# A change to a kernel

A Trainium2 kernel in raw Bass. Each change is traced through the code before it is run; then its result is given, and at the end why.

## The inputs

From the reference program:

~~~python
D_MODEL = 1024
BATCH = 1
SEQ = 256
DEPTH = 1
A_HEADS = 8
A_HEAD_DIM = 64
A_WIDTH = A_HEADS * A_HEAD_DIM
MOBA_BLOCK = 256
MOBA_TOPK = 3
MOBA_Q_CHUNK = 32
B_HEADS = 8
B_NOPE = 64
B_ROPE = 32
B_V = 64
B_WIDTH = B_HEADS * B_V
Q_LORA = 256
KV_LORA = 128
MLA_Q_BLOCK = 128
PEER_HEADS = 8
PEER_NKEYS = 128
PEER_EXPERTS = PEER_NKEYS * PEER_NKEYS
PEER_HALF = 128
PEER_QDIM = 2 * PEER_HALF
PEER_TOPK = 16
PEER_TOKEN_CHUNK = 128
ROPE_THETA = 10000.0
RMS_EPS = 1e-6
IN_WIDTHS = (A_WIDTH, A_WIDTH, A_WIDTH, Q_LORA, KV_LORA, B_ROPE, D_MODEL, D_MODEL)
IN_TOTAL = 3 * A_WIDTH + Q_LORA + KV_LORA + B_ROPE + 2 * D_MODEL
DEPTH_2 = 2
PLE_DIM = 256
N_EVEN = (DEPTH_2 + 1) // 2
N_ODD = DEPTH_2 // 2
A_WIDTH_2 = D_MODEL // 2
A_GROUPS = 4
A_GROUP_DIM = A_WIDTH_2 // A_GROUPS
A_CHUNK = 128
B_HEADS_2 = 4
B_HEAD_DIM = (D_MODEL // 2) // B_HEADS_2
B_WIDTH_2 = B_HEADS_2 * B_HEAD_DIM
B_CONV = 4
B_CHUNK = 64
C_HEADS = 8
C_HEAD_DIM = D_MODEL // (2 * C_HEADS)
Q_BLOCK = 128
def setup_inputs(seed=0):
    out = dict(first_inputs(seed))
    for name, value in second_inputs(seed + 1).items():
        if name != "x":
            out[name + "_2"] = value
    return out
def setup_inputs(seed=0):
    import zlib
    import numpy as np
    out = dict(_drawn_inputs(seed))
    spreads = {}
    factors = {'mix_norm_g': 7.725,
     'q_norm_g': 8.0,
     'kv_norm_g': 8.0,
     'ffn_norm_g': 26.08,
     'gmlp_v_gain_2': 3.643,
     'gdn_a_log_2': 3.092,
     'attn_q_gain_2': 2.991,
     'attn_k_gain_2': 3.301,
     'diff_lambda_2': 5.582,
     'ln_ple_2': 5.002}
    for name, (base, spread) in spreads.items():
        noise = np.random.default_rng([zlib.crc32(name.encode()), seed]).standard_normal(out[name].shape)
        drawn = base * np.exp(spread * noise) if base else spread * noise
        out[name] = __import__('jax').numpy.asarray(drawn.astype(out[name].dtype))
    for name, factor in factors.items():
        out[name] = (out[name] * factor).astype(out[name].dtype)
    return out
~~~

## The kernel

This version passes the check below. Parts that the changes do not touch are left out, as marked.

~~~python
from contextlib import ExitStack
import math
import numpy as np
import concourse.bass as bass
from concourse import mybir
F32 = mybir.dt.float32
F32R = mybir.dt.float32r
BF16 = mybir.dt.bfloat16
U32 = mybir.dt.uint32
I32 = mybir.dt.int32
ACT = mybir.ActivationFunctionType
ALU = mybir.AluOpType
AX_X = mybir.AxisListType.X
P = 128
SEQ, D = 256, 1024
NT = SEQ // P
# ... lines 17 to 25 left out
PE_H, NKEYS, TOPK = 8, 128, 16
# ... lines 27 to 35 left out
AHEAD = 3
# ... lines 37 to 54 left out
def chunk_plan():
    plan, first = [], {}
    def rows(name, src, blocks, c0, width):
        first[name] = len(plan)
        plan.extend((src, "row", k, c0, width) for k in blocks)
    def cols(name, src, blocks):
        first[name] = len(plan)
# ... lines 62 to 78 left out
    for layer in range(2):
# ... lines 80 to 83 left out
        first[f"mlp{layer}"] = len(plan)
        for f in range(D_FF // P + 1):
            if f < D_FF // P:
                plan.append((f"w_mlp1_{layer}", "col", f, 0, D))
# ... lines 88 to 90 left out
        rows(f"gate{layer}", f"w_gate_{layer}", range(KD), 0, D)
    return plan, first
PLAN, FIRST = chunk_plan()
GROUPS = ["qk", "vc", "ga", "gb", "qup", "kvup", "br_a", "br_b", "wout", "v", "zba", "uv", "out_e",
# ... lines 95 to 100 stand in the diff
LOOPS.update({FIRST[f"mlp{n}"] + MLP_SKIP: MLP_ROUNDS for n in range(2)})
SOLVE = [
    ("a", "kbT", "kT", -1), ("aT", "kT", "kbT", -1),
    ("N2", "N1T", "N1", 1), ("N2T", "N1", "N1T", 1),
# ... lines 105 to 122 left out
    for name, count in signals:
# ... lines 124 to 153 left out
def program(nc, ins, out):
    ctx = ExitStack()
    with ctx:
        base = -(-nc.sbuf_base // 32) * 32
        def at(name, offset, shape, dtype=F32):
            return nc.alloc_sbuf_tensor_at(name, shape, dtype, offset=base + offset)
        sems = {}
        def sem(name):
            name = SHARED.get(name, (name, 0))[0]
            if name not in sems:
                sems[name] = ctx.enter_context(nc.semaphore(name))
            return sems[name]
        def upto(name, value):
            return value + SHARED.get(name, (name, 0))[1]
        KB = 1024
        BIG, HT, MISC = 48 * KB, 176 * KB, 192 * KB
        w_raw = at("w_raw", 0, [P, RING, 1024])
        w_hi = at("w_hi", 16 * KB, [P, RING, 1024], F32R)
        w_lo = at("w_lo", 32 * KB, [P, RING, 1024], F32R)
        hT_hi = at("hT_hi", HT, [P, KD, SEQ], F32R)
        hT_lo = at("hT_lo", HT + 8 * KB, [P, KD, SEQ], F32R)
        misc_at = [MISC]
        def small(name, shape, dtype=F32):
            size = (2 if dtype == BF16 else 4) * int(np.prod(shape[1:]))
            t = at(name, misc_at[0], shape, dtype)
            misc_at[0] += -(-size // 32) * 32
            return t
        ident = small("ident", [P, P])
# ... lines 182 to 196 stand in the diff
        masks = at("masks", GT_AT, [P, 6, P])
        ones = at("ones", HOT2 + 3 * KB + KB // 2, [P, P])
        dist = at("dist", IS1, [P, 3 * P])
        ss = small("ss", [P, 2, 2])
        ms = small("ms", [P, 2])
        rstd = small("rstd", [P, 2])
        minus_half = small("minus_half", [P, 16])
        gsum = small("gsum", [P, 8])
        gvar = small("gvar", [P, 8])
        kdf = small("kdf", [P, 8])
        epsc = small("epsc", [P, 1])
        rows_f = small("rows_f", [P, N_FREQ])
        pos_i = small("pos_i", [P, 2], I32)
        pos_f = small("pos_f", [P, 2])
# ... lines 211 to 250 left out
        act_e = big("act_e", 0, [P, NKEYS, SEQ])
# ... lines 252 to 255 left out
        tk_v = big("tk_v", 105, [P, NT, 16, TOPK])
        tk_i = big("tk_i", 107, [P, NT, 16, TOPK], U32)
        tk_if = big("tk_if", 109, [P, NT, 16, TOPK])
        tk_bv = big("tk_bv", 111, [P, NT, PE_H, TOPK])
# ... lines 260 to 263 left out
        tk_sel = big("tk_sel", 118, [P, 2, NT, PE_H, TOPK])
        tk_e = big("tk_e", 96, [P, PE_H, TOPK, TOPK])
        W_hi = at("W_hi", HT, [P, 4, SEQ], F32R)
        W_lo = at("W_lo", HT + 12 * KB, [P, 4, SEQ], F32R)
# ... lines 268 to 327 left out
        x_dram = ins["x"].rearrange("(t p) d -> p t d", p=P)
        out_dram = out.rearrange("(t p) d -> p t d", p=P)
        x_spill = nc.dram_tensor("x_spill", [P, NT * D], F32).ap()
        acc = [ctx.enter_context(nc.psum_tensor(f"acc{i}", [P, 512], F32)) for i in range(4)]
# ... lines 332 to 337 stand in the diff
            if kind == "col":
                return ins[name][b]
            return ins[name][b * P:(b + 1) * P, c0:c0 + width]
        def splits_of(j):
# ... lines 342 to 355 left out
        def acc_full(eng, g, bank):
            if bank < 3:
                eng.wait_ge(sem("acc_full"), 3 * GROUPS.index(g) + bank + 1)
            else:
                used(eng, last_of[g])
        def used(eng, j, i=0):
            eng.wait_ge(sem(f"used{j % RING}"), upto(f"used{j % RING}", j // RING + i + 1))
        @block.sync
        def _(sp):
            sp.dma_start(X[:, 0, :], x_dram[:, 0, :]).then_inc(sem("x0_in"), 16)
            sp.dma_start(cols[:, :], ins["cols"]).then_inc(sem("cols_in"), 16)
            def load(j, src=None, i=0):
                s = j % RING
                use = j // RING + i
                if j >= RING:
                    sp.wait_ge(sem(f"hi{s}"), upto(f"hi{s}", use))
                    sp.wait_ge(sem(f"lo{s}"), upto(f"lo{s}", use))
                width = PLAN[j][4]
                sp.dma_start(w_raw[:, s, 0:width], src_of(j) if src is None else src).then_inc(
                    sem(f"raw{s}"), 16)
            j = 0
            while j < len(PLAN):
                if j == RING:
                    sp.dma_start(pos_i[:, :], ins["positions"]).then_inc(sem("pos_in"), 16)
                    sp.dma_start(rows_f[:, :], ins["freqs"].to_broadcast([P, N_FREQ])).then_inc(
                        sem("freq_in"), 16)
                if j == FIRST["query"] + 8:
                    sp.wait_ge(sem("ev_wout"), upto("ev_wout", 4))
# ... lines 384 to 393 stand in the diff
                        sem("rows_in"), 16)
                for layer in range(2):
                    if j == FIRST[f"ple{layer}"]:
                        mixed = "ev_out_o" if layer else "ev_out_e"
                        sp.wait_ge(sem(mixed), upto(mixed, 4))
                        sp.dma_start(p_raw[:, :, :], ins["p"][layer]).then_inc(sem("p_in"), 16)
                if j in LOOPS:
                    with sp.Fori(0, LOOPS[j]) as i:
                        for q in range(4):
                            name, kind, b = PLAN[j + q][:3]
                            n = i * (PLAN[j + 4 + q][2] - b) + b
                            src = ins[name][n] if kind == "col" else ins[name][bass.ds(n * P, P), :]
# ... lines 406 to 410 left out
            sp.wait_ge(sem("x_ple1"), upto("x_ple1", 4))
            sp.dma_start(out_dram, X[:, :, :]).then_inc(sem("stored"), 16)
            sp.wait_ge(sem("stored"), 16)
            sp.wait_ge(sem("x_spilled"), 16)
        @block.tensor
        def _(pe):
            mm = nc.tensor.matmul
# ... lines 418 to 427 stand in the diff
                            pe.wait_ge(sem(freed), upto(freed, 2 * t + n + 1))
                        mm(o, hi(t), w_hi[:, s, a:b], start=first, stop=False)
                        mm(o, hi(t), w_lo[:, s, a:b], start=False, stop=False)
                        m = mm(o, lo(t), w_hi[:, s, a:b], start=False, stop=last)
                        if last and 2 * t + n < 3:
                            m.then_inc(sem("acc_full"), 1)
                m.then_inc(sem(f"used{s}"), 1)
            def row_group(g, freed, hi=None, lo=None, blocks=None, norm=None, before=None,
                          stream=None):
                j0 = FIRST[g]
                hi = hi or (lambda k: lambda t: hT_hi[:, k, t * P:(t + 1) * P])
                lo = lo or (lambda k: lambda t: hT_lo[:, k, t * P:(t + 1) * P])
                count = last_of[g] - j0 + 1
                for k in range(count):
# ... lines 442 to 449 left out
            def col_chunk(j, i, bank, norm=None):
                s = j % RING
                chunk_in(j, i)
                wh = w_hi[:, s, :].rearrange("p (k n) -> p k n", k=KD)
                wl = w_lo[:, s, :].rearrange("p (k n) -> p k n", k=KD)
                o = col[bank][:, 0:SEQ]
                for k in range(KD):
                    if norm is not None:
                        block_in(norm, k)
                    mm(o, wh[:, k, :], hT_hi[:, k, :], start=k == 0, stop=False)
                    mm(o, wh[:, k, :], hT_lo[:, k, :], start=False, stop=False)
                    m = mm(o, wl[:, k, :], hT_hi[:, k, :], start=False, stop=k == KD - 1)
                m.then_inc(sem(f"used{s}"), 1)
# ... lines 463 to 474 left out
            def fills(name, banks, n0=0):
                for b, parts in enumerate(banks):
                    if b + n0 >= 2:
                        pe.wait_ge(sem(name + "_E"), upto(name + "_E", b + n0 - 1))
                    for c, src in parts:
                        rows_, n = src.shape[1], src.shape[0]
                        m = pe.transpose(mb[b % 2][0:rows_, c:c + n], src, ident[:, :])
                    m.then_inc(sem(name + "_T"), 1)
# ... lines 483 to 518 left out
            def scores(u):
# ... lines 520 to 523 left out
                mm(col[u % 2][:, P:3 * P], q[:, P:2 * P], k, start=True, stop=True).then_inc(
                    sem("scores"), 1)
            def causal_fills(u, probs, done, freed):
                if u >= 2:
                    pe.wait_ge(sem(freed), upto(freed, u - 1))
# ... lines 529 to 531 left out
                m.then_inc(sem(done), 1)
            def values(u, pt, v, o, done):
                mm(o(0), pt[:, 0:P], v(0), start=True, stop=True)
                mm(o(1), pt[:, P:2 * P], v(0), start=True, stop=False)
                mm(o(1), pt[:, 2 * P:3 * P], v(1), start=False, stop=True).then_inc(sem(done), 1)
# ... lines 537 to 563 left out
            pe.wait_ge(sem("merged"), 4)
# ... lines 565 to 568 left out
            for n in range(16):
                if n >= 2:
                    pe.wait_ge(sem("qp"), n - 1)
                col_chunk(FIRST["query"] + n, 0, n % 2, norm=1 if n == 0 else None)
            pe.wait_ge(sem("keys_in"), 16)
            pe.wait_ge(sem("qp"), 16)
            for t in range(NT):
                for b in range(4):
                    f = 4 * t + b
                    if f >= 2:
                        pe.wait_ge(sem("sc"), f - 1)
                    for q in range(4):
                        n = 4 * b + q
# ... lines 582 to 639 stand in the diff
                    pe.wait_ge(sem("conv"), n - 1)
                col_chunk(FIRST["qkv_e"] + n, 0, n % 2, norm=2 if n == 0 else None)
            def token_major():
                pe.wait_ge(sem("silu"), 12)
                fills("tok", [[(h * P, QKVF[:, 4 * m + h, t * P:(t + 1) * P]) for h in range(G_H)]
# ... lines 645 to 649 left out
            for t in range(NT):
                if t == 0:
                    pe.wait_ge(sem("g_ready"), upto("g_ready", 1))
                mm(mb[t][:, 0:G_H], masks[:, 2, :], stat[:, 16 + 4 * t:20 + 4 * t], start=True,
# ... lines 654 to 795 left out
            def scores1(w):
# ... lines 797 to 801 left out
                mm(col[w % 2][:, P:3 * P], q[:, P:2 * P], k, start=True, stop=True).then_inc(
# ... lines 803 to 818 left out
            for part in range(2):
                pe.wait_ge(sem("o1"), upto("o1", part + 1))
# ... lines 821 to 828 left out
        def _(act):
            f = nc.scalar.activation
            counts = {}
            def then(ins, name):
                counts[name] = counts.get(name, 0) + 1
                ins.then_inc(sem(name), 1)
                act.wait_ge(sem(name), upto(name, counts[name]))
            def split(j, i=0):
                s = j % RING
                act.wait_ge(sem(f"raw{s}"), upto(f"raw{s}", (j // RING + 1 + i) * 16))
                if j >= RING:
                    used(act, j - RING, i)
                w = PLAN[j][4] if j < len(PLAN) else D
                f(w_hi[:, s, 0:w], w_raw[:, s, 0:w], ACT.Copy).then_inc(sem(f"hi{s}"), 1)
            done = [0]
# ... lines 844 to 855 left out
            def norm_T(n, ahead=None):
                norms[0] += 1
                act.wait_ge(sem("rstd"), NT * (norms[0] + (n >= 2)))
                f(XN[:, 1, :], X[:, 1, :], ACT.Copy, scale=rstd[:, 1:2]).then_inc(sem("xn1"), 1)
                if ahead:
                    split_to(ahead)
                for k in range(KD):
                    if k % 2 == 0:
                        act.wait_ge(sem("xnT"), 4 * n + k // 2 + 1)
                    f(hT_hi[:, k, :], norm_banks[k // 2][:, (k % 2) * SEQ:(k % 2 + 1) * SEQ],
                      ACT.Copy, scale=cols[:, 8 * n + k:8 * n + k + 1]).then_inc(sem("hT_hi"), 1)
            def evacuate(g, dst, func, ev):
                for t in range(NT):
                    for n in range(2):
                        acc_full(act, g, 2 * t + n)
                        o = dst(t, n)
                        f(o, acc[2 * t + n][:, 0:o.shape[1]], func).then_inc(sem(ev), 1)
            halves = lambda m: lambda t, n: m[:, t, n * 512:(n + 1) * 512]
            def stream_hi(name, fills=range(4)):
                for b in fills:
                    act.wait_ge(sem(name + "_T"), upto(name + "_T", b + 1))
                    f(hT_hi[:, 2 * b:2 * b + 2, :].rearrange("p k s -> p (k s)"), mb[b % 2][:, :],
                      ACT.Copy).then_inc(sem(name + "_H"), 1)
# ... lines 879 to 907 left out
            for b in range(4):
                act.wait_ge(sem("qa_T"), upto("qa_T", b + 1))
                f(QTA[:, 2 * b:2 * b + 2, :].rearrange("p a s -> p (a s)"), mb[b % 2][:, :],
                  ACT.Copy).then_inc(sem("qa_E"), 1)
            for b in range(1, 8, 2):
                act.wait_ge(sem("qb_T"), upto("qb_T", b + 1))
                f(QTB[0:B_DK, 2 * b:2 * b + 2, :].rearrange("p a s -> p (a s)"), mb[1][0:B_DK, :],
                  ACT.Copy).then_inc(sem("qb_A"), 1)
            def copy_probs(u, dst, full, free, n, signal):
# ... lines 917 to 919 left out
                f(dst[:, n % 2, :], mb[n % 2][:, 0:3 * P], ACT.Copy).then_inc(sem(signal), 1)
# ... lines 921 to 937 left out
            norm(1, "ev_wout")
            norm_T(1)
            for n in range(16):
                split_to(FIRST["query"] + n + 4)
                used(act, FIRST["query"] + n)
                f(QPT[:, n, :], col[n % 2][:, 0:SEQ], ACT.Copy).then_inc(sem("qp"), 1)
            for b in range(8):
# ... lines 945 to 1002 stand in the diff
            norm(2, "ev_v")
            norm(3, "x_final")
            norm_T(2)
            for n in range(12):
# ... lines 1007 to 1010 left out
            for t in range(NT):
                acc_full(act, "zba", 2 * t)
                f(Z[:, t, :], acc[2 * t][:, :], ACT.Silu).then_inc(sem("ev_zba"), 1)
                acc_full(act, "zba", 2 * t + 1)
                f(stat[:, 8 * t:8 * t + 8], acc[2 * t + 1][:, 0:8], ACT.Copy).then_inc(
# ... lines 1016 to 1022 left out
            act.wait_ge(sem("sp"), upto("sp", 1))
            f(stat[:, 48:56], stat[:, 48:56], ACT.Exp).then_inc(sem("sp_exp"), 1)
            act.wait_ge(sem("sp"), upto("sp", 2))
# ... lines 1026 to 1036 left out
            for t in range(NT):
                acc_full(act, "uv", 2 * t)
                f(UV[:, t, 0:512], acc[2 * t][:, :], ACT.Gelu_apprx_tanh).then_inc(sem("ev_uv"), 1)
# ... lines 1040 to 1070 left out
            for n in range(1, 8, 2):
                act.wait_ge(sem("fT_T"), upto("fT_T", n + 1))
                f(fT[:, n % 4, n // 4, :, :].rearrange("p h d -> p (h d)"), mb[1][:, :],
                  ACT.Copy).then_inc(sem("fT_A"), 1)
# ... lines 1075 to 1077 left out
            for s, (result, _, _, _) in enumerate(SOLVE):
# ... lines 1079 to 1082 left out
                for t in range(NT):
                    if result in PLAIN:
                        n = NT * s + t
                        act.wait_ge(sem("sv"), n + 1)
                        f(plain[result][:, t, :, :].rearrange("p h f -> p (h f)"),
                          (acc + col)[n % 6][:, :], ACT.Copy).then_inc(sem("sv_A"), 1)
# ... lines 1089 to 1096 left out
            def mlp(layer):
                j0 = FIRST[f"mlp{layer}"]
                f0 = layer * D_FF // P
                def relu2(blk, j, i, s):
# ... lines 1101 to 1103 left out
                    f(H_r[:, s, :], col[s][:, 0:SEQ], ACT.Relu).then_inc(sem("relu"), 1)
# ... lines 1105 to 1141 left out
            def squares1(part):
                act.wait_ge(sem("pv1"), 4 * part + 4)
# ... lines 1144 to 1172 left out
        def _(pool):
            g = nc.gpsimd
            counts = {}
            def then(ins, name):
                counts[name] = counts.get(name, 0) + 1
                ins.then_inc(sem(name), 1)
                pool.wait_ge(sem(name), upto(name, counts[name]))
# ... lines 1180 to 1190 left out
            g.iota(iota_row[:, :], [[1, P]], base=0, channel_multiplier=0,
                   allow_small_or_imprecise_dtypes=True).then_inc(sem("iota"), 1)
            def rest(j, i=0):
                s = j % RING
                pool.wait_ge(sem(f"hi{s}"), upto(f"hi{s}", j // RING + 1 + i))
                if j >= RING:
                    used(pool, j - RING, i)
                w = PLAN[j][4]
# ... lines 1199 to 1206 stand in the diff
                           allow_small_or_imprecise_dtypes=True).then_inc(sem("iota"), 1)
                then(g.memset(ones[:, :], 1.0), "ones")
                def within(m, size):
                    v = masks[:, m, :].rearrange("p (b f) -> p b f", f=size)
# ... lines 1211 to 1236 left out
            def row_rstd():
                for t in range(NT):
                    r = slice(t, t + 1)
                    pool.wait_ge(sem("ss"), 4 * norms[0] + 2 * t + 2)
                    then(g.tensor_tensor(ms[:, r], ss[:, t, 0:1], ss[:, t, 1:2], ALU.add), "ms")
                    then(g.tensor_scalar(ms[:, r], ms[:, r], EPS, None, ALU.add), "ms")
                    g.tensor_tensor(rstd[:, r], ms[:, r], minus_half[:, r], ALU.pow).then_inc(
# ... lines 1244 to 1250 left out
            def delta_and_gmlp_maps():
# ... lines 1252 to 1263 left out
                for t in range(NT):
                    for m in range(M_G):
                        i = 4 * t + m
                        x = UV[:, t, 512 + m * P:512 + (m + 1) * P]
                        last = g.tensor_scalar(x, x, gsum[:, i:i + 1], gvar[:, i:i + 1], ALU.add,
# ... lines 1269 to 1324 left out
        def _(dve):
            v = nc.vector
            counts = {}
            def then(ins, name="dve"):
                counts[name] = counts.get(name, 0) + 1
                ins.then_inc(sem(name), 1)
                dve.wait_ge(sem(name), upto(name, counts[name]))
# ... lines 1332 to 1334 left out
            def over(ap, shape, axis):
                return ap.unsqueeze(axis).to_broadcast(shape)
            def hi_lo(hi, lo, src, name):
                then(v.tensor_copy(hi, src))
                then(v.tensor_tensor(lo, src, hi.bitcast(F32), ALU.subtract), name)
# ... lines 1340 to 1346 left out
            def norm_T(n, between=None):
# ... lines 1348 to 1353 left out
                for k in range(KD):
                    if k % 2 == 0:
                        dve.wait_ge(sem("hT_hi"), KD * n + k + 2)
                    v.scalar_tensor_tensor(
                        out=hT_lo[:, k, :], in0=norm_banks[k // 2][:, (k % 2) * SEQ:(k % 2 + 1) * SEQ],
                        scalar=cols[:, 8 * n + k:8 * n + k + 1], in1=hT_hi[:, k, :].bitcast(F32),
                        op0=ALU.mult, op1=ALU.subtract).then_inc(sem("hT"), 1)
            def stream_T(name, fills=range(4)):
                for b in fills:
                    dve.wait_ge(sem(name + "_H"), upto(name + "_H", b + 1))
                    k = slice(2 * b, 2 * b + 2)
                    v.tensor_tensor(hT_lo[:, k, :].rearrange("p k s -> p (k s)"), mb[b % 2][:, :],
                                    hT_hi[:, k, :].bitcast(F32).rearrange("p k s -> p (k s)"),
                                    ALU.subtract).then_inc(sem(name + "_E"), 1)
# ... lines 1368 to 1379 left out
            def residual(g, old=X):
                for t, n, a in banks(g):
                    c = slice(n * 512, (n + 1) * 512)
                    v.tensor_tensor(X[:, t, c], a[:, :], old[:, t, c], ALU.add).then_inc(
# ... lines 1384 to 1486 left out
            for t, n, a in banks("br_b"):
                c = slice(n * 512, (n + 1) * 512)
# ... lines 1489 to 1491 left out
                go(v.tensor_tensor(M[:, t, c], M[:, t, c], M2[:, t, c], ALU.add), "merged")
            stream_T("m")
            residual("wout")
            norm_T(1)
            def top16(values, index, scores, rest):
                then(v.max(values[:, 0:8], scores))
                then(v.max_index(index[:, 0:8], values[:, 0:8], scores))
# ... lines 1499 to 1514 stand in the diff
            then(v.tensor_scalar(tk_pa[:, 0], tk_bp[:, :, :, :], 4, None, ALU.logical_shift_right))
# ... lines 1516 to 1530 stand in the diff
                                         AX_X, ALU.add))
            bv = tk_bv[:, :, :, :].rearrange("p t h k -> p (t h) k")
            then(v.tensor_copy(stat[:, 0:16], bv[:, :, 0]))
            then(v.tensor_tensor(bv, bv, over(stat[:, 0:16], [P, 16, TOPK], 2), ALU.subtract),
                 "best")
            dve.wait_ge(sem("best_exp"), upto("best_exp", 1))
            then(v.tensor_reduce(stat[:, 16:32], bv, AX_X, ALU.add))
# ... lines 1538 to 1609 stand in the diff
                gated_lo(NKEYS - 2 + q, q + 2)
            dve.wait_ge(sem("x_back"), 16)
            residual("v", XB)
            dve.wait_ge(sem("rows_in"), 16)
            for t in range(NT):
                row_rstd(t)
                for h in range(2):
                    c = slice(h * 512, (h + 1) * 512)
# ... lines 1618 to 1646 left out
            then(v.tensor_scalar(u, e, 1.0, None, ALU.add), "sp")
# ... lines 1648 to 1788 left out
            def mlp(layer):
                j0 = FIRST[f"mlp{layer}"]
                f0 = layer * D_FF // P
                def squares(blk, s):
# ... lines 1793 to 1795 left out
                    v.tensor_tensor(H_lo[:, s, :], H_q[:, s, :], H_hi[:, s, :].bitcast(F32),
                                    ALU.subtract).then_inc(sem("H"), 1)
# ... lines 1798 to 1806 left out
            def gated_projection(layer, n):
                norm_T(n, between=lambda: evac(f"ple{layer}", half(G2)))
                for b in range(5):
# ... lines 1810 to 1813 left out
                    if b:
                        dve.wait_ge(sem("dve"), counts["dve"] - (b < 4))
                        t, c = (b - 1) // 2, slice(((b - 1) % 2) * 512, ((b - 1) % 2 + 1) * 512)
                        v.tensor_tensor(X[:, t, c], X[:, t, c], G2[:, t, c], ALU.add).then_inc(
# ... lines 1818 to 1823 left out
            dve.wait_ge(sem("iota"), 4)
# ... lines 1825 to 1858 left out
            def heads_out1(part):
                for t in range(NT):
                    dve.wait_ge(sem("o1_r"), upto("o1_r", NT * part + t + 1))
# ... lines 1862 to 1901 left out
def kernel(**inputs):
# ... lines 1903 to 1917 left out
    keys = np.stack([a["peer_sub_keys_1"][0], a["peer_sub_keys_2"][0]], 1)
# ... lines 1919 to 1960 left out
~~~

## The check

Each version is built for the chip and then run in the instruction-level simulator with its race detector on. The run must end, and the outputs must be finite and agree with the reference within bounds. A version can fail by a data race, a semaphore race, a deadlock, NaN or inf, wrong values, a read of memory that it has not written, or a refusal by the build. The simulator fills memory that was never written with NaN and refuses most reads of bytes that still belong to an earlier tile.

## Change 1, to the kernel above

~~~diff
--- before.py
+++ after.py
@@ -95,6 +95,9 @@
           "mlp0", "ple0", "gate0", "q1", "k1", "v1", "out_o", "mlp1", "ple1", "gate1"]
 U0, V0 = FIRST["u"], FIRST["v"]
 HALF = NKEYS // 2
+QUAD = 4
+STEPS = SEQ // QUAD
+LOOPED = HALF - 4
 MLP_SKIP = 3
 MLP_ROUNDS = (D_FF // P - 2) // 2
 LOOPS = {U0: NKEYS // 4, V0: NKEYS // 4}
@@ -182,15 +185,19 @@
         iota_row = small("iota_row", [P, P])
         cols = small("cols", [P, C_ALL])
         GT_AT = misc_at[0]
-        g_parts = small("g_parts", [P, 2, SEQ], F32R)
+        gT = small("gT", [P, SEQ])
+        small("spare", [P, SEQ])
         i1T = small("i1T", [P, SEQ], BF16)
         i2T = small("i2T", [P, SEQ], BF16)
         HOT2 = misc_at[0]
-        hot2 = small("hot2", [P, 2, 4, NKEYS], F32R)
+        hot2 = small("hot2", [P, 2, 4, NKEYS])
         IS1 = misc_at[0]
-        is1 = small("is1", [P, 4, HALF])
-        hot1 = small("hot1", [P, 2, 4, 2, HALF], F32R)
-        g4 = small("g4", [P, 4, HALF])
+        small("spare1", [P, SEQ])
+        HOT1 = misc_at[0]
+        hot1 = small("hot1", [P, 2, 4, NKEYS])
+        small("spare2", [P, SEQ])
+        W0_hi = at("W0_hi", HOT2, [P, 2, SEQ], F32R)
+        W0_lo = at("W0_lo", HOT1, [P, 2, SEQ], F32R)
         causal = at("causal", GT_AT, [P, 3 * P])
         causal1 = at("causal1", HOT2 + 2 * KB, [P, 3 * P])
         WST = at("WST", HOT2, [P, M_G, P])
@@ -332,6 +339,11 @@
         col = [ctx.enter_context(nc.psum_tensor(f"col{i}", [P, 512], F32)) for i in range(2)]
         mb = [ctx.enter_context(nc.psum_tensor(f"mb{i}", [P, 512], F32)) for i in range(2)]
         norm_banks = [col[0], col[1], mb[0], mb[1]]
+        iota_ps = acc[0][:, 0:P]
+        first_ps = acc[0][:, P:P + SEQ]
+        index_ps = acc[1]
+        is_ps = acc[1]
+        gelu_ps = [acc[2], acc[3]]
         block = ctx.enter_context(nc.Block())
         def src_of(j):
             name, kind, b, c0, width = PLAN[j]
@@ -384,10 +396,10 @@
                     sp.dma_start(x_spill, X[:, :, :]).then_inc(sem("x_spilled"), 16)
                     sp.dma_start(KST[:, :, :], ins["sub_keys"]).then_inc(sem("keys_in"), 16)
                 if j == FIRST["qkv_e"]:
-                    used(sp, V0 - 1)
+                    used(sp, V0 + 1)
                     sp.wait_ge(sem("x_spilled"), 16)
                     sp.dma_start(XB[:, :, :], x_spill).then_inc(sem("x_back"), 16)
-                    sp.wait_ge(sem("gate"), NKEYS)
+                    sp.wait_ge(sem("gate"), STEPS)
                     sp.dma_start(WST[:, :, :], ins["gmlp_w"]).then_inc(sem("wst_in"), 16)
                     sp.wait_ge(sem("W_lo"), ROWS_OVER)
                     sp.dma_start(rows[:, :], ins["rows"].to_broadcast([P, R_ALL])).then_inc(
@@ -418,10 +430,12 @@
             def chunk_in(j, i=0):
                 pe.wait_ge(sem(f"hi{j % RING}"), upto(f"hi{j % RING}", j // RING + i + 1))
                 pe.wait_ge(sem(f"lo{j % RING}"), upto(f"lo{j % RING}", j // RING + i + 1))
-            def row_chunk(j, i, hi, lo, first, last, freed=None):
+            def row_chunk(j, i, hi, lo, first, last, freed=None, second_half=None):
                 s = j % RING
                 chunk_in(j, i)
                 for t in range(NT):
+                    if t and second_half:
+                        second_half()
                     for n, (a, b) in enumerate(splits_of(j)):
                         o = acc[2 * t + n][:, 0:b - a]
                         if first and freed:
@@ -582,58 +596,52 @@
                         m = mm(mb[f % 2][:, q * P:(q + 1) * P], QPT[:, n, t * P:(t + 1) * P],
                                KST[:, n, :], start=True, stop=True)
                     m.then_inc(sem("scT"), 1)
-            def u_round(r):
-                for q in range(4):
-                    n = r * 4 + q
-                    if not (isinstance(n, int) and n < 2):
-                        pe.wait_ge(sem("gelu"), n - 1)
-                    col_chunk(U0 + q, r, q % 2)
-                    yield q
-            def gates(n, q):
-                pe.wait_ge(sem("hot"), n + 1)
+            def u_chunk(q, r):
+                n = r * 4 + q
                 if not (isinstance(n, int) and n < 2):
-                    pe.wait_ge(sem("gated"), n - 1)
-                for t in range(4):
-                    m = mm(mb[q % 2][:, t * P:(t + 1) * P], hot2[:, q % 2, t, :],
-                           hot1[:, q % 2, t, :, :].rearrange("p a c -> p (a c)"), start=True,
-                           stop=True)
+                    pe.wait_ge(sem("gelu"), n - 1)
+                col_chunk(U0 + q, r, q % 2)
+            def gates(s):
+                pe.wait_ge(sem("hot"), s + 1)
+                if s >= 2:
+                    pe.wait_ge(sem("gated"), s - 1)
+                for t in range(QUAD):
+                    m = mm(mb[s % 2][:, t * P:(t + 1) * P], hot2[:, s % 2, t, :],
+                           hot1[:, s % 2, t, :], start=True, stop=True)
                 m.then_inc(sem("gate"), 1)
             def v_round(r, first=False, last=False):
                 for q in range(4):
                     n = r * 4 + q
+                    hi, lo = (W0_hi, W0_lo) if first and q < 2 else (W_hi, W_lo)
                     pe.wait_ge(sem("W_hi"), n + 1)
                     pe.wait_ge(sem("W_lo"), n + 1)
-                    row_chunk(V0 + q, r, lambda t: W_hi[:, q, t * P:(t + 1) * P],
-                              lambda t: W_lo[:, q, t * P:(t + 1) * P],
-                              first and q == 0, last and q == 3)
-                    yield q
-            QUARTER = HALF // 4
-            for _ in u_round(0):
-                pass
-            with pe.Fori(1, QUARTER) as r:
-                for _ in u_round(r):
-                    pass
-            pe.wait_ge(sem("sc"), 8)
-            pe.wait_ge(sem("picks"), upto("picks", 1))
-            pick_maps = [tk_bv[:, :, :, :], tk_sel[:, 0, :, :, :], tk_sel[:, 1, :, :, :]]
-            fills("pk", [[((m % 2) * SEQ + t * P, pick_maps[m][:, t].rearrange("p h k -> p (h k)"))
-                          for m in ms for t in range(NT)] for ms in ((0, 1), (2,))])
+                    row_chunk(V0 + q, r, lambda t: hi[:, q, t * P:(t + 1) * P],
+                              lambda t: lo[:, q, t * P:(t + 1) * P],
+                              first and q == 0, last and q == 3,
+                              second_half=(lambda: pe.wait_ge(sem("u_gated"), STEPS))
+                              if first and q == 0 else None)
+            for q in range(4):
+                u_chunk(q, 0)
+            with pe.Fori(1, LOOPED // 4) as r:
+                for q in range(4):
+                    u_chunk(q, r)
+            for n in range(LOOPED, HALF):
+                if n == HALF - 2:
+                    pe.wait_ge(sem("sc"), 8)
+                    pe.wait_ge(sem("picks"), upto("picks", 1))
+                    pick_maps = [tk_bv[:, :, :, :], tk_sel[:, 0, :, :, :], tk_sel[:, 1, :, :, :]]
+                    fills("pk", [[((m % 2) * SEQ + t * P,
+                                   pick_maps[m][:, t].rearrange("p h k -> p (h k)"))
+                                  for m in ms for t in range(NT)] for ms in ((0, 1), (2,))])
+                u_chunk(n % 4, n // 4)
             pe.wait_ge(sem("pk_E"), upto("pk_E", 2))
-            for q in u_round(QUARTER):
-                gates(q, q)
-            with pe.Fori(QUARTER + 1, 2 * QUARTER) as r:
-                for q in u_round(r):
-                    gates((r - QUARTER) * 4 + q, q)
-            for q in v_round(0, first=True):
-                gates(HALF + q, q)
-            with pe.Fori(1, QUARTER) as r:
-                for q in v_round(r):
-                    gates(r * 4 + q + HALF, q)
-            with pe.Fori(QUARTER, 2 * QUARTER - 1) as r:
-                for _ in v_round(r):
-                    pass
-            for _ in v_round(2 * QUARTER - 1, last=True):
-                pass
+            for s in range(STEPS):
+                gates(s)
+                u_chunk(s % 4, (HALF + s) // 4)
+            v_round(0, first=True)
+            with pe.Fori(1, NKEYS // 4 - 1) as r:
+                v_round(r)
+            v_round(NKEYS // 4 - 1, last=True)
             norm_T(2)
             for n in range(12):
                 if n >= 2:
@@ -945,58 +953,52 @@
                 act.wait_ge(sem("scT"), b + 1)
                 f(SC[:, b // 4, 4 * (b % 4):4 * (b % 4) + 4, :].rearrange("p a n -> p (a n)"),
                   mb[b % 2][:, :], ACT.Copy).then_inc(sem("sc"), 1)
-            def gates_of(q):
-                return mb[q % 2][:, :].rearrange("p (t a c) -> p t a c", t=4, a=2)
-            def gate_rest(n, q):
-                act.wait_ge(sem("gate"), n + 1)
-                if not (isinstance(n, int) and n == 0):
-                    act.wait_ge(sem("gated"), n)
-                f(g4[:, :, :], gates_of(q)[:, :, 1, :], ACT.Copy).then_inc(sem("gate_rest"), 1)
-            def u_round(r, gates_from=None):
+            def u_chunk(q, r):
+                split(U0 + q + AHEAD, r)
+                used(act, U0 + q, r)
+                f(act_e[:, r * 4 + q, :], col[q % 2][:, 0:SEQ], ACT.Gelu).then_inc(sem("gelu"), 1)
+            def u_chunk_gated(s):
+                n, known = HALF + s, QUAD * (s + 1)
+                split(U0 + n + AHEAD)
+                used(act, U0 + n)
+                if s >= 2:
+                    act.wait_ge(sem("u_gated"), s - 1)
+                x = f(gelu_ps[s % 2][:, 0:known], col[n % 2][:, 0:known], ACT.Gelu)
+                if known < SEQ:
+                    x = f(act_e[:, n, known:SEQ], col[n % 2][:, known:SEQ], ACT.Gelu)
+                x.then_inc(sem("gelu"), 1)
+            assert done[0] == U0 + AHEAD
+            with act.Fori(0, LOOPED // 4 - 1) as r:
                 for q in range(4):
-                    split(U0 + q + AHEAD, r)
-                    used(act, U0 + q, r)
-                    f(act_e[:, r * 4 + q, :], col[q % 2][:, 0:SEQ], ACT.Gelu).then_inc(
-                        sem("gelu"), 1)
-                    if gates_from is not None:
-                        gate_rest(r * 4 + q - gates_from, q)
-            assert done[0] == U0 + AHEAD
-            with act.Fori(0, HALF // 4 - 2) as r:
-                u_round(r)
+                    u_chunk(q, r)
             act.wait_ge(sem("best"), upto("best", 1))
             f(tk_bv[:, :, :, :], tk_bv[:, :, :, :], ACT.Exp).then_inc(sem("best_exp"), 1)
-            with act.Fori(HALF // 4 - 2, HALF // 4) as r:
-                u_round(r)
+            for n in range(LOOPED - 4, HALF):
+                u_chunk(n % 4, n // 4)
             act.wait_ge(sem("x_spilled"), 16)
             act.wait_ge(sem("pk_E"), upto("pk_E", 2))
-            u_round(HALF // 4, HALF)
-            with act.Fori(HALF // 4 + 1, NKEYS // 4) as r:
-                u_round(r, HALF)
+            for s in range(STEPS - 1):
+                u_chunk_gated(s)
+            def first_hi(q):
+                f(W0_hi[:, q, :], act_e[:, q, :], ACT.Copy).then_inc(sem("W_hi"), 1)
+            act.wait_ge(sem("gated"), STEPS)
+            first_hi(0)
+            first_hi(1)
+            u_chunk_gated(STEPS - 1)
             def gated_hi(r, q):
                 c = 4 * r + q % 4 if q < 4 else 4 * (r + 1) + q % 4
                 q, n = q % 4, r if q < 4 else r + 1
                 if not (isinstance(c, int) and c < 4):
                     used(act, V0 + q, n - 1)
                 f(W_hi[:, q, :], act_e[:, c, :], ACT.Copy).then_inc(sem("W_hi"), 1)
-            def v_round(r, count=4, rests=False):
+            def v_round(r, count=4):
                 for q in range(4):
                     split(V0 + q + AHEAD, r)
                     if q < count:
                         gated_hi(r, q + 2)
-                    if rests:
-                        gate_rest(r * 4 + q + HALF, q)
-            act.wait_ge(sem("gated"), HALF)
-            used(act, V0 - 1)
-            gated_hi(0, 0)
-            gated_hi(0, 1)
-            v_round(0, rests=True)
-            with act.Fori(1, HALF // 4 - 1) as r:
-                v_round(r, rests=True)
-            v_round(HALF // 4 - 1, count=2, rests=True)
-            act.wait_ge(sem("gated"), NKEYS)
-            gated_hi(HALF // 4, 0)
-            gated_hi(HALF // 4, 1)
-            with act.Fori(HALF // 4, NKEYS // 4 - 1) as r:
+            act.wait_ge(sem("u_gated"), STEPS)
+            v_round(0)
+            with act.Fori(1, NKEYS // 4 - 1) as r:
                 v_round(r)
             v_round(NKEYS // 4 - 1, count=2)
             done[0] = FIRST["qkv_e"] + AHEAD
@@ -1199,8 +1201,8 @@
                 g.tensor_tensor(w_lo[:, s, 0:w], w_raw[:, s, 0:w], w_hi[:, s, 0:w].bitcast(F32),
                                 ALU.subtract).then_inc(sem(f"lo{s}"), 1)
             def block_masks():
-                pool.wait_ge(sem("gate"), NKEYS)
-                pool.wait_ge(sem("hot"), NKEYS)
+                pool.wait_ge(sem("gate"), STEPS)
+                used(pool, V0 + 1)
                 causal_mask(causal1)
                 for c, base in ((0, 0), (1, P), (2, 0)):
                     g.iota(dist[:, c * P:(c + 1) * P], [[-1, P]], base=base, channel_multiplier=1,
@@ -1499,16 +1501,24 @@
                 then(v.match_replace(rest, values[:, 0:8], scores, LOWEST))
                 then(v.max(values[:, 8:16], rest))
                 then(v.max_index(index[:, 8:16], values[:, 8:16], rest))
+            dve.wait_ge(sem("ev_wout"), upto("ev_wout", 4))
+            dve.wait_ge(sem("iota"), 1)
+            then(v.tensor_copy(iota_ps, iota_row[:, :]))
             for t in range(NT):
                 for n in range(16):
                     if n % 4 == 0:
                         dve.wait_ge(sem("sc"), 4 * t + n // 4 + 1)
                     top16(tk_v[:, t, n, :], tk_i[:, t, n, :], SC[:, t, n, :], tk_s2[:, 0:NKEYS])
-            then(v.tensor_copy(tk_if[:, :, :, :], tk_i[:, :, :, :]))
+            index = index_ps[:, :].rearrange("p (t n a) -> p t n a", t=NT, n=16)
+            first = first_ps.rearrange("p (t h a) -> p t h a", t=NT, h=PE_H)
+            then(v.tensor_copy(index, tk_i[:, :, :, :]))
+            for t in range(NT):
+                then(v.tensor_copy(first[:, t], tk_v[:, t, :, :].rearrange(
+                    "p (h m) a -> p m h a", m=2)[:, 0]))
             for t in range(NT):
                 for h in range(PE_H):
                     then(v.tensor_tensor(tk_c[:, :].rearrange("p (a b) -> p a b", a=TOPK),
-                                         over(tk_v[:, t, 2 * h, :], [P, TOPK, TOPK], 2),
+                                         over(first[:, t, h, :], [P, TOPK, TOPK], 2),
                                          over(tk_v[:, t, 2 * h + 1, :], [P, TOPK, TOPK], 1),
                                          ALU.add))
                     top16(tk_bv[:, t, h, :], tk_bp[:, t, h, :], tk_c[:, :], tk_s2[:, :])
@@ -1516,15 +1526,14 @@
             then(v.tensor_scalar(tk_pa[:, 1], tk_bp[:, :, :, :], 15, None, ALU.bitwise_and))
             then(v.tensor_copy(tk_pf[:, :, :, :, :].rearrange("p m t h k -> p (m t h k)"),
                                tk_pa[:, :, :, :, :].rearrange("p m t h k -> p (m t h k)")))
-            dve.wait_ge(sem("iota"), 1)
             for m in range(2):
                 for t in range(NT):
-                    ix = tk_if[:, t, :, :].rearrange("p (h m) a -> p m h a", m=2)[:, m]
+                    ix = index[:, t, :, :].rearrange("p (h m) a -> p m h a", m=2)[:, m]
                     e = tk_e[:, :, :, :].rearrange("p h k a -> p (h k) a")
                     then(v.tensor_tensor(
                         e, over(tk_pf[:, m, t, :, :].rearrange("p h k -> p (h k)"),
                                 [P, PE_H * TOPK, TOPK], 2),
-                        over(iota_row[:, 0:TOPK], [P, PE_H * TOPK, TOPK], 1), ALU.is_equal))
+                        over(iota_ps[:, 0:TOPK], [P, PE_H * TOPK, TOPK], 1), ALU.is_equal))
                     then(v.tensor_tensor(tk_e[:, :, :, :], tk_e[:, :, :, :],
                                          over(ix, [P, PE_H, TOPK, TOPK], 2), ALU.mult))
                     then(v.tensor_reduce(tk_sel[:, m, t, :, :].rearrange("p h k -> p (h k)"), e,
@@ -1538,72 +1547,57 @@
             then(v.reciprocal(stat[:, 16:32], stat[:, 16:32]))
             then(v.tensor_tensor(bv, bv, over(stat[:, 16:32], [P, 16, TOPK], 2), ALU.mult), "picks")
             dve.wait_ge(sem("pk_T"), upto("pk_T", 1))
-            hi_lo(g_parts[:, 0, :], g_parts[:, 1, :], mb[0][:, 0:SEQ], "dve")
+            then(v.tensor_copy(gT[:, :], mb[0][:, 0:SEQ]))
             then(v.tensor_copy(i1T[:, :], mb[0][:, SEQ:2 * SEQ]), "pk_E")
             dve.wait_ge(sem("pk_T"), upto("pk_T", 2))
             then(v.tensor_copy(i2T[:, :], mb[1][:, 0:SEQ]), "pk_E")
-            def hot(n, n_half, q, part):
-                if not (isinstance(n, int) and n < 2):
-                    dve.wait_ge(sem("gate"), n - 1)
-                tok = bass.ds(n_half * 4, 4)
-                v.tensor_tensor(hot2[:, q % 2, :, :], over(iota_row[:, :], [P, 4, NKEYS], 1),
-                                over(i2T[:, tok], [P, 4, NKEYS], 2), ALU.is_equal).then_inc(
-                    sem("hot2"), 1)
-                if not (isinstance(n, int) and n == 0):
-                    dve.wait_ge(sem("hot"), n)
-                v.tensor_tensor(is1[:, :, :], over(iota_row[:, part * HALF:(part + 1) * HALF],
-                                                   [P, 4, HALF], 1),
-                                over(i1T[:, tok], [P, 4, HALF], 2), ALU.is_equal).then_inc(
-                    sem("hot1"), 1)
-                dve.wait_ge(sem("hot1"), n + 1)
-                v.tensor_tensor(
-                    hot1[:, q % 2, :, :, :], is1[:, :, :].unsqueeze(2).to_broadcast([P, 4, 2, HALF]),
-                    g_parts[:, :, tok].bitcast(F32).rearrange("p a t -> p t a").unsqueeze(3)
-                    .to_broadcast([P, 4, 2, HALF]), ALU.mult).then_inc(sem("hot"), 1)
-            def apply_gates(n, n_half, q, part):
-                dve.wait_ge(sem("gate_rest"), n + 1)
-                v.tensor_tensor(g4[:, :, :], mb[q % 2][:, :].rearrange(
-                    "p (t a c) -> p t a c", t=4, a=2)[:, :, 0, :], g4[:, :, :], ALU.add).then_inc(
-                    sem("gate_sum"), 1)
-                dve.wait_ge(sem("gate_sum"), n + 1)
-                e = act_e[:, part * HALF:(part + 1) * HALF, bass.ds(n_half * 4, 4)]
-                v.tensor_tensor(e, g4[:, :, :].rearrange("p t c -> p c t"), e,
-                                ALU.mult).then_inc(sem("gated"), 1)
-            def gated_lo(c, q):
+            def hot(s):
+                if s >= 2:
+                    dve.wait_ge(sem("gate"), s - 1)
+                tok = slice(QUAD * s, QUAD * s + QUAD)
+                keys = over(iota_ps, [P, QUAD, NKEYS], 1)
+                is1 = is_ps[:, :].rearrange("p (t c) -> p t c", t=QUAD)
+                v.tensor_tensor(is1, keys, over(i1T[:, tok], [P, QUAD, NKEYS], 2),
+                                ALU.is_equal).then_inc(sem("hot1"), 1)
+                v.tensor_tensor(hot2[:, s % 2, :, :], keys, over(i2T[:, tok], [P, QUAD, NKEYS], 2),
+                                ALU.is_equal).then_inc(sem("hot2"), 1)
+                dve.wait_ge(sem("hot1"), s + 1)
+                v.tensor_tensor(hot1[:, s % 2, :, :], is1, over(gT[:, tok], [P, QUAD, NKEYS], 2),
+                                ALU.mult).then_inc(sem("hot"), 1)
+                dve.wait_ge(sem("hot"), s + 1)
+            def apply_gates(s):
+                dve.wait_ge(sem("gate"), s + 1)
+                known = HALF + s
+                tok = slice(QUAD * s, QUAD * s + QUAD)
+                gate = mb[s % 2][:, :].rearrange("p (t c) -> p c t", t=QUAD)
+                v.tensor_copy(act_e[:, known:NKEYS, tok], gate[:, known:NKEYS, :]).then_inc(
+                    sem("gate_kept"), 1)
+                e = act_e[:, 0:known, tok]
+                v.tensor_tensor(e, gate[:, 0:known, :], e, ALU.mult).then_inc(sem("gated"), 1)
+            def merge(s):
+                dve.wait_ge(sem("gelu"), HALF + s + 1)
+                dve.wait_ge(sem("gate_kept"), s + 1)
+                dve.wait_ge(sem("gated"), s + 1)
+                e = act_e[:, HALF + s, 0:QUAD * (s + 1)]
+                v.tensor_tensor(e, gelu_ps[s % 2][:, 0:QUAD * (s + 1)], e, ALU.mult).then_inc(
+                    sem("u_gated"), 1)
+            def gated_lo(c, q, hi=W_hi, lo=W_lo):
                 dve.wait_ge(sem("W_hi"), c + 1)
-                v.tensor_tensor(W_lo[:, q, :], act_e[:, c, :],
-                                W_hi[:, q, :].bitcast(F32), ALU.subtract).then_inc(
-                    sem("W_lo"), 1)
-            ROUNDS = HALF // 4
-            hot(0, 0, 0, 0)
-            hot(1, 1, 1, 0)
+                v.tensor_tensor(lo[:, q, :], act_e[:, c, :], hi[:, q, :].bitcast(F32),
+                                ALU.subtract).then_inc(sem("W_lo"), 1)
+            hot(0)
+            hot(1)
+            dve.wait_ge(sem("x_spilled"), 16)
             dve.wait_ge(sem("gelu"), HALF)
-            with dve.Fori(0, ROUNDS - 1) as r:
-                for q in range(4):
-                    apply_gates(r * 4 + q, r * 4 + q, q, 0)
-                    hot(r * 4 + q + 2, r * 4 + q + 2, q, 0)
-            for q in range(4):
-                n = HALF - 4 + q
-                apply_gates(n, n, q, 0)
-                hot(n + 2, (n + 2) % HALF, q, (n + 2) // HALF)
-            dve.wait_ge(sem("gelu"), NKEYS)
-            gated_lo(0, 0)
-            gated_lo(1, 1)
-            with dve.Fori(0, ROUNDS - 1) as r:
-                for q in range(4):
-                    gated_lo(r * 4 + q + 2, (q + 2) % 4)
-                    apply_gates(r * 4 + q + HALF, r * 4 + q, q, 1)
-                    hot(r * 4 + q + HALF + 2, r * 4 + q + 2, q, 1)
-            for q in range(4):
-                n = HALF - 4 + q
-                if q < 2:
-                    gated_lo(n + 2, q + 2)
-                apply_gates(n + HALF, n, q, 1)
-                if q < 2:
-                    hot(n + HALF + 2, n + 2, q, 1)
-            gated_lo(HALF, 0)
-            gated_lo(HALF + 1, 1)
-            with dve.Fori(ROUNDS, 2 * ROUNDS - 1) as r:
+            for s in range(STEPS):
+                apply_gates(s)
+                if s + 2 < STEPS:
+                    hot(s + 2)
+                if s == STEPS - 1:
+                    gated_lo(0, 0, W0_hi, W0_lo)
+                    gated_lo(1, 1, W0_hi, W0_lo)
+                merge(s)
+            with dve.Fori(0, NKEYS // 4 - 1) as r:
                 for q in range(4):
                     gated_lo(r * 4 + q + 2, (q + 2) % 4)
             for q in range(2):
~~~

### Trace

1. Hunks in order.
- Constants: QUAD=4, STEPS=64, LOOPED=60 (HALF=64).
- SBUF: g_parts becomes gT plus a spare; is1 and g4 become spares; hot1 and hot2 become F32. W0_hi lies on HOT2 and W0_lo on HOT1.
- PSUM: acc[0] holds iota_ps and first_ps, acc[1] holds index_ps then is_ps, acc[2] and acc[3] are gelu_ps.
- SP: waits move to `used(sp, V0 + 1)` and `gate` 64.
- PE: `second_half` hook, unrolled gates, V round 0 on W0.
- ACT: `u_chunk_gated`, `first_hi`; gate_rest is gone.
- Pool: `block_masks` waits.
- DVE: top-16 reads PSUM; new hot, apply_gates, merge, gated_lo.

2. SBUF sizes. gT 1 KB + spare 1 KB equals the old g_parts 2 KB. hot2 is 2·4·128·4 = 4 KB as before, hot1 4 KB as before, and spare1 and spare2 are 1 KB each like is1 and g4. Nothing after them moves. W0_hi (2 KB) covers hot2 slot 0, W0_lo (2 KB) covers hot1 slot 0.

3. Operand legality. The Trainium skill's PSUM page allows a VectorE instruction one PSUM tensor input. Does any instruction have two? The tk_c add: `first` in PSUM, tk_v in SBUF. The is_equal: tk_pf in SBUF, iota_ps in PSUM. The mult by ix: tk_e in SBUF. hot: keys with i1T or i2T; is1 with gT. apply_gates: gate with act_e. merge: gelu_ps with act_e. One each. PSUM writes by DVE and ACT are F32. index_ps is 2·16·16 = 512 floats, first_ps 2·8·16 = 256 at column 128; both fit a bank. The gate matmuls have F32 on both sides and 4·128 output columns, one bank.

4. PSUM owners before the change of use. acc banks last held "wout"; DVE waits `ev_wout` 4 before writing acc[0]. ACT first writes acc[2] after `pk_E` 2, which DVE raises later still. hot(0) overwrites index_ps after the selection ops, each closed by `then`. These reuses are ordered.

5. hot, by number. s=0,1 have no wait; s=2 waits `gate` 1, so gates(0) has finished slot 0; s=63 waits gate 62, so gates(61) has left slot 1. is1 is rewritten only after `hot` s. The mult waits hot1. PE waits only `hot` s+1, not hot2: can hot2 still be in flight? hot2 is issued before the mult on the same VectorE queue, which the skill calls strict FIFO. Strict FIFO alone does not by itself say that writes finish in order; the removed code likewise let PE wait on `hot` alone, with hot2 the earlier op, but it had an intervening is1 whose completion was awaited. Here hot2 sits directly before the mult. The skill's DRAIN account says the next DVE op does not start until the pipe empties, but also that the DRAIN is no data-visibility fence. The mult itself reads nothing of hot2, and its completion increment comes after the later op finished; the old hot2 also lacked its own wait and was covered only by a later op's completion. The same premise carries both, and a small doubt remains.

6. gates and mb. gates(s) waits `gated` s-1, meaning apply_gates(s-2) has read mb[s%2]; its copy precedes that op. gates(0) and gates(1) follow `pk_E` 2, after which the fills are read. The two mb banks alternate.

7. act_e coverage. For chunk 64+m, ACT writes raw gelu at tokens 4(m+1) to 255, and gelu_ps holds tokens 0 to 4m+3. At step s, DVE copies gates into chunks 64+s to 127 at tokens 4s to 4s+3, and multiplies chunks 0 to 63+s.
- s=0: copy chunks 64–127, tokens 0–3; multiply 0–63, which `gelu` 64 closes.
- s=30: chunk 93 (m=29) at tokens 120–123 was written by ACT (known=120), and merge(29) already waited gelu 94.
- s=63: copy chunk 127, tokens 252–255; multiply 0–126. merge multiplies all 256 tokens of chunk 127; no raw tail exists there.
ACT's and DVE's writes in one chunk are disjoint. Each product is formed once. merge waits gate_kept, gated and gelu.

8. Old contents of chunks 64–127 (tk_*, the spilled X). DVE waits x_spilled; ACT waits x_spilled and `pk_E` 2; the transposes of tk_bv and tk_sel are finished before `pk_T`. The placements of the other big tensors are left out, but their PE and DVE uses end before picks.

9. gelu_ps reuse: ACT at s waits `u_gated` s-1, so merge(s-2) has read that bank. merge(s) and ACT's next write use different banks.

10. Could the unrolled tail deadlock? PE stops before chunk 62 for picks; ACT passes `best` after chunk 55, and best_exp feeds picks. PE needs gelu n-1, and ACT needs nothing from PE beyond chunk 61 before picks arrives. In the gated part, PE gates(s) needs hot s+1, given by hot(s) during DVE step s-2, and gated s-1. merge(s) needs ACT s, which needs PE chunk 64+s, behind gates(s). No cycle. At s=63: merge(62) needs ACT 62, before first_hi. apply_gates(63) gives gated 64, first_hi gives W_hi 2, gated_lo runs, ACT does chunk 127, merge(63) gives u_gated 64.

11. V start. W0_hi is written after gated 64, hence after gates(63) has read hot2. W0_lo follows W_hi. PE's V0 writes acc[0] and acc[1] after W_lo 1, which follows hot(63) on DVE; before t=1 it waits `u_gated` 64, so acc[2] and acc[3] have been read. The lambdas are used within the call, so their captured hi and lo are current.

12. The removed `used(act, V0 - 1)`: W_hi lies over hT_hi. ACT waits `used(act, U0 + n)` for chunk 127 before its last gelu, then `u_gated` 64 before W_hi[2]. The hazard is covered.

13. Counts. W_hi: 2 + 4 + 30·4 + 2 = 128, ending at c=127. W_lo: 2 + 31·4 + 2 = 128. For c=4, ACT waits used of V0 before slot 0; c=6 waits V0+2. Splits run U0+3 to V0+130, matching `done[0] = FIRST["qkv_e"] + AHEAD`.

14. Later overlays. WST covers W0_hi: SP waits `used` V0+1 and gate 64. masks cover gT and i1T: gate 64 implies hot 64. dist covers spare1 and 512 bytes of W0_lo: Pool waits `used` V0+1. The call site of block_masks is left out; its old wait, gate 128, already needed later V chunks than V0+1.

15. Weighing: no certain fault. The riskiest new access is PE's write of acc[2] and acc[3] in V0 against merge's reads, closed by `pe.wait_ge(sem("u_gated"), STEPS)`. The remaining doubt is the completion order behind `hot`, on the premise described in step 5. The forecast is a pass.

Verdict before the run: it passes the check (chance of passing: 83 in 100).

### Result

The version passed the check. It also gave the right result on a Trainium2 chip.

## Why change 1 passed

A near version failed with a data race:

~~~text
PsumBankConflict: PSUM bank conflict (core 0): Activation WRITE(acc2) and the earlier DVE READ(acc2) both use PSUM bank 2, partitions 0-31, and nothing orders them: the earlier instruction is DVE instruction #492 and engine Activation is only synchronized with DVE instructions through #491.
Prior Instruction I-11497 : DVE TensorTensor wait:S[gated]>=1 out=[dt.float32@act_e_120_set+16384:[[32768, 128], [1, 4]]] in=[dt.float32@acc2_set:[[512, 128], [1, 4]], dt.float32@act_e_120_set+16384:[[32768, 128], [1, 4]]] op=AluOpType.mult  update:S[merged]++1
[cut]
~~~

From that version to this one:

~~~diff
--- before.py
+++ after.py
@@ -619,5 +619,5 @@
                               lambda t: lo[:, q, t * P:(t + 1) * P],
                               first and q == 0, last and q == 3,
-                              second_half=(lambda: pe.wait_ge(sem("merged"), STEPS))
+                              second_half=(lambda: pe.wait_ge(sem("u_gated"), STEPS))
                               if first and q == 0 else None)
             for q in range(4):
@@ -963,5 +963,5 @@
                 used(act, U0 + n)
                 if s >= 2:
-                    act.wait_ge(sem("merged"), s - 1)
+                    act.wait_ge(sem("u_gated"), s - 1)
                 x = f(gelu_ps[s % 2][:, 0:known], col[n % 2][:, 0:known], ACT.Gelu)
                 if known < SEQ:
@@ -997,5 +997,5 @@
                     if q < count:
                         gated_hi(r, q + 2)
-            act.wait_ge(sem("merged"), STEPS)
+            act.wait_ge(sem("u_gated"), STEPS)
             v_round(0)
             with act.Fori(1, NKEYS // 4 - 1) as r:
@@ -1581,5 +1581,5 @@
                 e = act_e[:, HALF + s, 0:QUAD * (s + 1)]
                 v.tensor_tensor(e, gelu_ps[s % 2][:, 0:QUAD * (s + 1)], e, ALU.mult).then_inc(
-                    sem("merged"), 1)
+                    sem("u_gated"), 1)
             def gated_lo(c, q, hi=W_hi, lo=W_lo):
                 dve.wait_ge(sem("W_hi"), c + 1)
~~~

The easiest place to break is the reuse of `gelu_ps`. ACT rewrites acc[2] or acc[3] two steps after its last write there, while DVE's `merge` may still be reading that bank. The guard is `act.wait_ge(sem("u_gated"), s - 1)`, fed only by `merge` through `sem("u_gated"), 1)` in the printed lines. At s=2 it demands 1, which is merge(0).

In the near version the same counts ran on `merged`. That semaphore was already in use: the br_b loop ends with `"merged")`, and PE waits `pe.wait_ge(sem("merged"), 4)` before the query chunks. With 4 already counted, the waits for s=2 to 5 pass at once, and later ones stay four merges behind.

The message fits. DVE's read is acc2 with `[1, 4]` elements waiting `gated>=1`, and its output is act_e plus 16384 elements, which is chunk 64. That is merge(0), and ACT's write is likely the s=2 gelu. ACT was ordered only through DVE #491, and merge(0) is #492.

The other two waits for 64 would likewise have been met after 60 merges; the race on ACT came first. The rule that any two engines on one PSUM bank and quadrant must be ordered is stated by the Trainium skill's PSUM page and the message; the stale count comes from the code.

The trace in hindsight. The forecast was right. Steps 9 and 11 decided it, but step 9 checked only the value s-1 and did not ask whether the name had earlier increments; it is sound because `u_gated` is new. Step 15 named PE's V0 write as riskiest, while the near run failed at ACT's write.

Step 7, false: "ACT's and DVE's writes in one chunk are disjoint". In chunk 93 ACT writes tokens 120 to 255, and DVE at s=30 multiplies tokens 120 to 123 in place; merge(29)'s wait on `gelu` 94 orders them.

Step 8 guessed about tensors whose placements are left out. Step 5's doubt over hot2 was cleared by the simulator pass, and the chip run gave the right result.

To carry over. When a change adds waits that count from zero, check that the semaphore's name has no increments earlier in the program, because a reused name can satisfy the first waits before the new producer has run.
